# SBUF placement of the attention key and probability tensors and the DFT tables, with a smaller DMA scratch reservation

A Trainium2 kernel in raw Bass, reviewed for correctness before it was run.

## The reference

~~~python
import jax, jax.numpy as jnp
from jax import lax
import numpy as np
D_MODEL = 2048
BATCH = 1
SEQ = 256
DEPTH = 2
GRID_W = 64
CTX_LEN = 256
N_MIXERS = 2
MIXER_MLA = 0
MIXER_FOURIER = 1
N_MLA_LAYERS = (DEPTH + 1) // 2
N_FNO_LAYERS = DEPTH // 2
N_HEADS = 16
Q_LORA = 512
KV_LORA = 512
QK_NOPE = 128
QK_ROPE = 64
V_DIM = 128
ROPE_BASE = 10000.0
Q_BLOCK = 128
SM_SCALE = (QK_NOPE + QK_ROPE) ** -0.5
FNO_GROUPS = 8
FNO_GROUP_DIM = D_MODEL // FNO_GROUPS
D_FF = 5632
CONV_W = 3
NORM_EPS = 1e-6
N_MOD = 6
kernel_name = "hybrid_mla_fnet_convffn_dit"
def _rmsnorm(x, g):
    xf = x.astype(jnp.float32)
    y = xf * lax.rsqrt(jnp.mean(xf * xf, axis=-1, keepdims=True) + NORM_EPS)
    return (y * g.astype(jnp.float32)).astype(x.dtype)
def _ada(cond, w, b):
    m = jax.nn.silu(cond) @ w + b
    m = m.reshape(m.shape[:-1] + (N_MOD, D_MODEL))
    return jnp.split(m, N_MOD, axis=-2)
def _modulate(h, shift, scale):
    return h * (1 + scale) + shift
def _axial_rope_tables(n, dtype):
    rows = n // GRID_W
    r, col = jnp.meshgrid(jnp.arange(rows, dtype=jnp.float32),
                          jnp.arange(GRID_W, dtype=jnp.float32), indexing="ij")
    r = r.reshape(-1)
    col = col.reshape(-1)
    half = QK_ROPE // 2
    inv_freq = jnp.power(ROPE_BASE, -jnp.arange(0, half, 2, dtype=jnp.float32) / half)
    ang_r = r[:, None] * inv_freq
    ang_c = col[:, None] * inv_freq
    ang = jnp.concatenate([ang_r, ang_r, ang_c, ang_c], axis=-1)
    return jnp.cos(ang).astype(dtype), jnp.sin(ang).astype(dtype)
def _rotate_axial(u):
    half = QK_ROPE // 2
    q = half // 2
    a1, a2 = u[..., :q], u[..., q:half]
    b1, b2 = u[..., half:half + q], u[..., half + q:]
    return jnp.concatenate([-a2, a1, -b2, b1], axis=-1)
def _apply_rope(u, cos, sin):
    return u * cos + _rotate_axial(u) * sin
def _mla_down(h, w_dqkv):
    d = h @ w_dqkv
    return d[..., :Q_LORA], d[..., Q_LORA:Q_LORA + KV_LORA], d[..., Q_LORA + KV_LORA:]
def _mla_queries(c_q, g_q, w_uq):
    b, n, _ = c_q.shape
    q = (_rmsnorm(c_q, g_q) @ w_uq).reshape(b, n, N_HEADS, QK_NOPE + QK_ROPE)
    return q[..., :QK_NOPE], q[..., QK_NOPE:]
def _mla_keys(c_kv, g_kv, w_ukv):
    b, n, _ = c_kv.shape
    kv = (_rmsnorm(c_kv, g_kv) @ w_ukv).reshape(b, n, N_HEADS, QK_NOPE + V_DIM)
    return kv[..., :QK_NOPE], kv[..., QK_NOPE:]
def _attend(qn, qr, kn, kr, v):
    s = jnp.einsum("bqhd,bkhd->bhqk", qn, kn) + jnp.einsum("bqhr,bkr->bhqk", qr, kr)
    p = jax.nn.softmax(s.astype(jnp.float32) * SM_SCALE, axis=-1).astype(v.dtype)
    return jnp.einsum("bhqk,bkhd->bqhd", p, v)
def _mla(hx, hc, w_dqkv, g_q, g_kv, w_uq, w_ukv, w_o, cos, sin, ctx_out):
    b, n, _ = hx.shape
    cq_x, ckv_x, kr_x = _mla_down(hx, w_dqkv)
    qn_x, qr_x = _mla_queries(cq_x, g_q, w_uq)
    qr_x = _apply_rope(qr_x, cos[None, :, None, :], sin[None, :, None, :])
    kn_x, v_x = _mla_keys(ckv_x, g_kv, w_ukv)
    kr_x = _apply_rope(kr_x, cos[None], sin[None])
    cq_c, ckv_c, kr_c = _mla_down(hc, w_dqkv)
    kn_c, v_c = _mla_keys(ckv_c, g_kv, w_ukv)
    kn = jnp.concatenate([kn_c, kn_x], axis=1)
    kr = jnp.concatenate([kr_c, kr_x], axis=1)
    v = jnp.concatenate([v_c, v_x], axis=1)
    nb = n // Q_BLOCK
    def to_blocks(t):
        return jnp.moveaxis(t.reshape((b, nb, Q_BLOCK) + t.shape[2:]), 1, 0)
    def block(qs):
        qn_b, qr_b = qs
        return _attend(qn_b, qr_b, kn, kr, v)
    o = lax.map(block, (to_blocks(qn_x), to_blocks(qr_x)))
    o = jnp.moveaxis(o, 0, 1).reshape(b, n, N_HEADS * V_DIM)
    yx = o @ w_o
    yc = None
    if ctx_out:
        qn_c, qr_c = _mla_queries(cq_c, g_q, w_uq)
        oc = _attend(qn_c, qr_c, kn_c, kr_c, v_c)
        yc = oc.reshape(b, hc.shape[1], N_HEADS * V_DIM) @ w_o
    return yx, yc
def _fourier_mix(h, w):
    b, n, _ = h.shape
    hg = h.astype(jnp.float32).reshape(b, n, FNO_GROUPS, FNO_GROUP_DIM)
    f = jnp.fft.fft2(hg, axes=(1, 3), norm="ortho").real
    return f.reshape(b, n, D_MODEL).astype(h.dtype) @ w
def _dwconv3(u, w, bias):
    up = jnp.pad(u, ((0, 0), (1, 1), (0, 0)))
    return up[:, :-2] * w[0] + up[:, 1:-1] * w[1] + up[:, 2:] * w[2] + bias
def _conv_ffn(h, w_up, conv_w, conv_b, w_down):
    u = _dwconv3(h @ w_up, conv_w, conv_b)
    val, gate = jnp.split(u, 2, axis=-1)
    return (val * jax.nn.silu(gate)) @ w_down
def setup_inputs(seed: int = 0) -> dict:
    key = jax.random.key(seed)
    ks = jax.random.split(key, 20)
    nrm = jax.random.normal
    f32 = jnp.float32
    D = D_MODEL
    return {
        "x": nrm(ks[0], (BATCH, SEQ, D), f32),
        "c": nrm(ks[1], (BATCH, D), f32),
        "ctx": nrm(ks[2], (BATCH, CTX_LEN, D), f32),
        "c_ctx": nrm(ks[3], (D,), f32),
        "ada_w": nrm(ks[4], (DEPTH, D, N_MOD * D), f32) * D ** -0.5,
        "ada_b": nrm(ks[5], (DEPTH, N_MOD * D), f32) * 0.02,
        "norm1_g": 1.0 + 0.02 * nrm(ks[6], (DEPTH, D), f32),
        "norm2_g": 1.0 + 0.02 * nrm(ks[7], (DEPTH, D), f32),
        "mla_w_dqkv": nrm(ks[8], (N_MLA_LAYERS, D, Q_LORA + KV_LORA + QK_ROPE), f32) * D ** -0.5,
        "mla_q_norm_g": 1.0 + 0.02 * nrm(ks[9], (N_MLA_LAYERS, Q_LORA), f32),
        "mla_kv_norm_g": 1.0 + 0.02 * nrm(ks[10], (N_MLA_LAYERS, KV_LORA), f32),
        "mla_w_uq": nrm(ks[11], (N_MLA_LAYERS, Q_LORA, N_HEADS * (QK_NOPE + QK_ROPE)), f32) * Q_LORA ** -0.5,
        "mla_w_ukv": nrm(ks[12], (N_MLA_LAYERS, KV_LORA, N_HEADS * (QK_NOPE + V_DIM)), f32) * KV_LORA ** -0.5,
        "mla_w_o": nrm(ks[13], (N_MLA_LAYERS, N_HEADS * V_DIM, D), f32) * (N_HEADS * V_DIM) ** -0.5,
        "fno_w": nrm(ks[14], (N_FNO_LAYERS, D, D), f32) * D ** -0.5,
        "ffn_w_up": nrm(ks[15], (DEPTH, D, 2 * D_FF), f32) * D ** -0.5,
        "ffn_conv_w": nrm(ks[16], (DEPTH, CONV_W, 2 * D_FF), f32) * CONV_W ** -0.5,
        "ffn_conv_b": nrm(ks[17], (DEPTH, 2 * D_FF), f32) * 0.02,
        "ffn_w_down": nrm(ks[18], (DEPTH, D_FF, D), f32) * D_FF ** -0.5,
        "final_norm_g": 1.0 + 0.02 * nrm(ks[19], (D,), f32),
    }
def reference(x, c, ctx, c_ctx, ada_w, ada_b, norm1_g, norm2_g, mla_w_dqkv, mla_q_norm_g,
              mla_kv_norm_g, mla_w_uq, mla_w_ukv, mla_w_o, fno_w, ffn_w_up, ffn_conv_w,
              ffn_conv_b, ffn_w_down, final_norm_g):
    n = x.shape[1]
    cos, sin = _axial_rope_tables(n, x.dtype)
    for i in range(DEPTH):
        kind = i % N_MIXERS
        j = i // N_MIXERS
        ctx_later = any(l % N_MIXERS == MIXER_MLA for l in range(i + 1, DEPTH))
        sh1, sc1, g1, sh2, sc2, g2 = _ada(c, ada_w[i], ada_b[i])
        hx = _modulate(_rmsnorm(x, norm1_g[i]), sh1, sc1)
        hc = None
        if kind == MIXER_MLA or ctx_later:
            csh1, csc1, cg1, csh2, csc2, cg2 = _ada(c_ctx, ada_w[i], ada_b[i])
            hc = _modulate(_rmsnorm(ctx, norm1_g[i]), csh1, csc1)
        if kind == MIXER_MLA:
            yx, yc = _mla(hx, hc, mla_w_dqkv[j], mla_q_norm_g[j], mla_kv_norm_g[j], mla_w_uq[j],
                          mla_w_ukv[j], mla_w_o[j], cos, sin, ctx_later)
        else:
            yx = _fourier_mix(hx, fno_w[j])
            yc = _fourier_mix(hc, fno_w[j]) if ctx_later else None
        x = x + g1 * yx
        x = x + g2 * _conv_ffn(_modulate(_rmsnorm(x, norm2_g[i]), sh2, sc2),
                               ffn_w_up[i], ffn_conv_w[i], ffn_conv_b[i], ffn_w_down[i])
        if ctx_later:
            ctx = ctx + cg1 * yc
            ctx = ctx + cg2 * _conv_ffn(_modulate(_rmsnorm(ctx, norm2_g[i]), csh2, csc2),
                                        ffn_w_up[i], ffn_conv_w[i], ffn_conv_b[i], ffn_w_down[i])
    return _rmsnorm(x, final_norm_g)
_drawn_inputs = setup_inputs
def setup_inputs(seed=0):
    import zlib
    import numpy as np
    out = dict(_drawn_inputs(seed))
    spreads = {}
    factors = {'norm1_g': 6.941,
     'norm2_g': 2.841,
     'mla_q_norm_g': 8.0,
     'mla_kv_norm_g': 8.0,
     'ffn_conv_b': 3.589,
     'final_norm_g': 2.922}
    for name, (base, spread) in spreads.items():
        noise = np.random.default_rng([zlib.crc32(name.encode()), seed]).standard_normal(out[name].shape)
        drawn = base * np.exp(spread * noise) if base else spread * noise
        out[name] = __import__('jax').numpy.asarray(drawn.astype(out[name].dtype))
    for name, factor in factors.items():
        out[name] = (out[name] * factor).astype(out[name].dtype)
    return out
~~~

## The kernel before

This version passed the check below.

Parts that the change does not touch are left out, as marked.

~~~python
from contextlib import ExitStack
import numpy as np
import concourse.bass as bass
from concourse import mybir
P = 128
D = 2048
KT = D // P
SEQ = 256
NTOK = 2 * SEQ
HEADS = 16
LORA = 512
LT = LORA // P
ROPE = 64
VD = 128
SM_SCALE = (128 + ROPE) ** -0.5
EPS = 1e-6
D_FF = 5632
FT = D_FF // P
PARTS = (32, 12)
UNIT = P
CH = 8 * UNIT
RING = 4
EARLY_RING = 2 * RING
ARING = 2
GRID_W = 64
QUARTERS = 4
QK = KT // QUARTERS
MODS_EARLY = 2 * QUARTERS
N_ADA0 = QUARTERS * KT
PLAN = [("ada", g, k) for g in range(QUARTERS) for k in range(KT)]
PLAN += [("kr", 0, 0), ("kr", 0, 1)] + [("cq", t, e) for t in range(LT) for e in range(2)]
C_OF = {step: c for c, step in enumerate(PLAN)}
N_PRO = len(PLAN)
C_RAW = N_PRO - 2
C_HEAD = N_PRO
N_HEAD = 2 * HEADS
C_WO = C_HEAD + N_HEAD
C_FFN0 = C_WO + 2 * KT
N_FFN = FT * 4 + FT * KT // 8
C_FNO = C_FFN0 + N_FFN
C_FFN1 = C_FNO + 2 * KT
N_CHUNKS = C_FFN1 + N_FFN
SH1, SC1, G1, SH2, SC2, G2 = range(6)
ADA_BLOCKS = [(G1, 1), (SC2, 1), (SH2, 1), (G2, 2), (6 + SC1, 2), (6 + SH2, 1), (6 + SC2, 1), (6 + G2, 1)]
B_DQKV, B_HEADS, B_WO, B_UP0, B_DOWN0, B_PART0, B_FNO, B_UP1 = range(8)
ADA_AT = [0]
for _first, _n in ADA_BLOCKS:
    ADA_AT.append(ADA_AT[-1] + KT * _n)
N_ADA = ADA_AT[-1]
def backbone(nc, xT, ctxT, cond, ada_late, ada_b, gains, lat_gains, weights, kv_weights, conv, consts, rope,
             dft, outT):
    f32, f32r = mybir.dt.float32, mybir.dt.float32r
    ALU, ACT, AX = mybir.AluOpType, mybir.ActivationFunctionType, mybir.AxisListType
    es = ExitStack()
    with es:
        base = -(-nc.sbuf_base // 64) * 64
        room = nc.sbuf_usable_end - base
        es.enter_context(nc.sbuf_tensor("arena", [P, (room - 64) // 4], f32))
        cursor = [0]
        def at(name, shape, dtype, offset):
            return nc.alloc_sbuf_tensor_at(name, shape, dtype, offset=base + offset)
        def place(name, shape, dtype=f32):
            offset = cursor[0]
            cursor[0] += -(-4 * int(np.prod(shape[1:])) // 32) * 32
            assert cursor[0] <= room - 64, (name, cursor[0], room)
            return at(name, shape, dtype, offset)
        x = place("x", [P, KT, SEQ])
        h_hi = place("h_hi", [P, KT, SEQ], f32r)
        h_at = cursor[0]
        h_lo = place("h_lo", [P, KT, SEQ], f32r)
        h_pre = at("h_pre", [P, KT, SEQ], f32, h_at)
        cursor[0] += 64
        early = at("early", [P, EARLY_RING, CH], f32, cursor[0])
        raw = place("raw", [P, RING, CH])
        ada = place("ada", [P, ARING, D])
        w_hi = place("w_hi", [P, RING, CH], f32r)
        w_lo = place("w_lo", [P, RING, CH], f32r)
        acc0_at = cursor[0]
        acc0 = place("acc0", [P, D])
        rs_at = cursor[0]
        rstd = place("rstd", [P, NTOK])
        sq = place("sq", [P, NTOK])
        sqt_at = cursor[0]
        sqt = place("sqt", [P, 2, SEQ])
        cq_sq = at("cq_sq", [P, LT, SEQ], f32, rs_at + 4 * NTOK)
        conv_at = cursor[0]
        conv_s = place("conv_s", [P, 2 * FT, 4])
        const_s = place("const_s", [P, 2, P])
        mod = place("mod", [P, 12, KT])
        mod_c = place("mod_c", [P, 2, KT])
        bias_s = place("bias_s", [P, 12, KT])
        gain_s = place("gain_s", [P, 5, KT])
        lgain_s = place("lgain_s", [P, 2, LT])
        scl = place("scl", [P, 5, KT])
        cond_s = place("cond_s", [P, KT, 2])
        silu_c = place("silu_c", [P, KT, 2])
        silu_s = place("silu_s", [P, KT, 4], f32r)
        negmax = place("negmax", [P, 2])
        psum_row = place("psum_row", [P, 2])
        rinv = place("rinv", [P, 2])
        warm = place("warm", [P, 1])
        ident, ones = const_s[:, 0, :], const_s[:, 1, :]
        cursor[0] += 32
        phase_at = cursor[0]
        ckv_hi = place("ckv_hi", [P, LT, NTOK], f32r)
        o = cursor[0]
        ckv_lo = place("ckv_lo", [P, LT, NTOK], f32r)
        ckv = at("ckv", [P, LT, NTOK], f32, o)
        cq_at = cursor[0]
        cq_hi = place("cq_hi", [P, LT, SEQ], f32r)
        o = cursor[0]
        cq_lo = place("cq_lo", [P, LT, SEQ], f32r)
        cq = at("cq", [P, LT, SEQ], f32, o)
        kr_at = cursor[0]
        kr_hi = place("kr_hi", [P, 2, NTOK], f32r)
        kr_lo = place("kr_lo", [P, 2, NTOK], f32r)
        kv_raw = at("kv_raw", [P, 2, CH], f32, kr_at)
        kv_hi = [at(f"kv_hi{e}", [P, CH], f32r, o) for e, o in enumerate((acc0_at, cq_at))]
        kv_lo = [at(f"kv_lo{e}", [P, CH], f32r, o + 4 * CH) for e, o in enumerate((acc0_at, cq_at))]
        heads_at = cursor[0]
        qn_hi = place("qn_hi", [P, 2, SEQ], f32r)
        qn_lo = place("qn_lo", [P, 2, SEQ], f32r)
        kn_hi = place("kn_hi", [P, 2, NTOK], f32r)
        kn_lo = place("kn_lo", [P, 2, NTOK], f32r)
        v_hi = place("v_hi", [P, 2, 4, 2 * VD], f32r)
        v_lo = place("v_lo", [P, 2, 4, 2 * VD], f32r)
        qr_hi = place("qr_hi", [P, 2, SEQ], f32r)
        qr_lo = place("qr_lo", [P, 2, SEQ], f32r)
        pt_at = cursor[0]
        pt_hi = place("pt_hi", [P, 4, SEQ], f32r)
        pt_lo = place("pt_lo", [P, 4, SEQ], f32r)
        rope_s = place("rope_s", [P, 2 * SEQ + P + 2])
        cos, sin, rot = rope_s[:, 0:SEQ], rope_s[:, SEQ:2 * SEQ], rope_s[:, 2 * SEQ:2 * SEQ + P]
        pairing = rope_s[0:4, 2 * SEQ + P:]
        early_rows = at("early_rows", [P, QUARTERS, CH], f32, phase_at)
        hc_hi = at("hc_hi", [P, KT, SEQ], f32r, heads_at)
        ctx_sq = at("ctx_sq", [P, KT, SEQ], f32, heads_at)
        hc_lo = at("hc_lo", [P, KT, SEQ], f32r, heads_at + 4 * KT * SEQ)
        ctx_s = at("ctx_s", [P, KT, SEQ], f32, heads_at + 4 * KT * SEQ)
        kro = at("kro", [P, NTOK], f32, pt_at + 2048)
        krt = at("krt", [P, SEQ], f32, pt_at + 4096)
        assert heads_at + 8 * KT * SEQ <= pt_at + 2048
        prob = at("prob", [P, 2, NTOK], f32, rs_at)
        qraw = at("qraw", [P, SEQ], f32, sqt_at)
        tq = at("tq", [P, SEQ], f32, sqt_at + 4 * SEQ)
        diag = at("diag", [P, 2, P], f32, conv_at)
        cursor[0] = phase_at
        a_hi = place("a_hi", [P, PARTS[0], SEQ], f32r)
        a_lo = place("a_lo", [P, PARTS[0], SEQ], f32r)
        cv = place("cv", [P, 2, 2, SEQ])
        ga = at("ga", [P, SEQ], f32, rs_at + 12 * SEQ)
        acc1 = place("acc1", [P, D])
        cursor[0] = phase_at
        ab_hi = place("ab_hi", [P, 2, 2, 2 * SEQ], f32r)
        cursor[0] = phase_at + 4 * PARTS[1] * SEQ
        dft_hi = place("dft_hi", [P, 2, 3 * SEQ], f32r)
        o = cursor[0]
        dft_lo = place("dft_lo", [P, 2, 3 * SEQ], f32r)
        dft_s = at("dft_s", [P, 2, 3 * SEQ], f32, o)
        assert cursor[0] <= phase_at + 4 * PARTS[0] * SEQ
        ab_lo = place("ab_lo", [P, 2, 2, 2 * SEQ], f32r)
        f_hi = place("f_hi", [P, KT, SEQ], f32r)
        f_lo = place("f_lo", [P, KT, SEQ], f32r)
        bank = [es.enter_context(nc.psum_tensor(f"bank{i}", [P, 512], f32)) for i in range(8)]
        sem = lambda name: es.enter_context(nc.semaphore(name))
        raw_in = [sem(f"raw_in{s}") for s in range(RING)]
        ada_in = [sem(f"ada_in{s}") for s in range(ARING)]
        early_in = [sem(f"early_in{s}") for s in range(EARLY_RING)]
        x_in, ctx_in = [[sem(f"{n}_in{r}") for r in range(4)] for n in ("x", "ctx")]
        cond_in, const_in, small_in, conv_in, dft_in = (
            sem(n) for n in ("cond_in", "const_in", "small_in", "conv_in", "dft_in"))
        stored = sem("stored")
        hi_done, lo_done, chunk_used = sem("hi_done"), sem("lo_done"), sem("chunk_used")
        silu_c_done, silu_split, ada_used = sem("silu_c_done"), sem("silu_split"), sem("ada_used")
        rows_out, rows_turned = sem("rows_out"), sem("rows_turned")
        acc_cleared, ada_summed, mod_done, scl_done = (
            sem("acc_cleared"), sem("ada_summed"), sem("mod_done"), sem("scl_done"))
        sq_done, sqt_done, norm_summed, var_done, std_done, rstd_done = (
            sem(n) for n in ("sq_done", "sqt_done", "norm_summed", "var_done", "std_done", "rstd_done"))
        sq0_done, lat_sq, lat_done, xr_done = sem("sq0_done"), sem("lat_sq"), sem("lat_done"), sem("xr_done")
        kv_in = [sem(f"kv_in{e}") for e in range(2)]
        kv_hi_done, kv_lo_done, kv_used = sem("kv_hi_done"), sem("kv_lo_done"), sem("kv_used")
        pre_done, h_hi_done, h_ready = sem("pre_done"), sem("h_hi_done"), sem("h_ready")
        lat_pre, lat_hi, lat_ready = sem("lat_pre"), sem("lat_hi"), sem("lat_ready")
        kr_taken, kr_rot, kr_step, kr_hi_done, kr_ready, kr_zero = (
            sem("kr_taken"), sem("kr_rot"), sem("kr_step"), sem("kr_hi_done"), sem("kr_ready"), sem("kr_zero"))
        tile_done, tile_taken, y_done, y_free = sem("tile_done"), sem("tile_taken"), sem("y_done"), sem("y_free")
        v_done, v_hi_done, v_taken, kn_done, kn_hi_done, kn_taken, qn_hi_done, qn_taken = (
            sem(n) for n in ("v_done", "v_hi_done", "v_taken", "kn_done", "kn_hi_done", "kn_taken", "qn_hi_done",
                             "qn_taken"))
        rq_taken, cos_done, rot_done, sin_done, rope_done, qr_hi_done, qr_ready = (
            sem(n) for n in ("rq_taken", "cos_done", "rot_done", "sin_done", "rope_done", "qr_hi_done", "qr_ready"))
        s_done, negmax_done, exp_done, rinv_done, diag_done = (
            sem(n) for n in ("s_done", "negmax_done", "exp_done", "rinv_done", "diag_done"))
        t_done, pt_hi_done, pt_ready, o_done, o_hi_done, o_taken = (
            sem(n) for n in ("t_done", "pt_hi_done", "pt_ready", "o_done", "o_hi_done", "o_taken"))
        mid_done, left_done, silu_done, gated, a_hi_done, a_ready = (
            sem(n) for n in ("mid_done", "left_done", "silu_done", "gated", "a_hi_done", "a_ready"))
        dft_hi_done, dft_ready, ab_done, ab_hi_done, ab_ready, f_hi_done = (
            sem(n) for n in ("dft_hi_done", "dft_ready", "ab_done", "ab_hi_done", "ab_ready", "f_hi_done"))
        T_UP0, T_DFT = 4, 4 + 2 * FT
        T_UP1 = T_DFT + KT
        Y_WO, Y_FFN0 = 0, KT
        Y_FNO, Y_FFN1 = Y_FFN0 + 2 * KT, Y_FFN0 + 3 * KT
        NRM_KV, NRM_Q, NRM_L0F, NRM_L1, NRM_L1F, NRM_OUT = 2, 3, 4, 5, 6, 7
        H_L0F, H_L1, H_L1F, H_OUT = 32, 48, 64, 80
        SQ_ADDS = KT - 1
        FOURIER_AT = (5, 9, 13)
        MOD_G2 = (MODS_EARLY + 4, MODS_EARLY + 8)
        def one(ap):
            return ap.rearrange("p o n -> p (o n)")
        def row(t, i):
            return one(t[:, bass.ds(i, 1), :])
        def source(c):
            return early[:, c % EARLY_RING, :] if c < C_RAW else raw[:, c % RING, :]
        def early_bank(g, e):
            return 4 + (2 * g + e) % 3
        def cq_bank(t):
            return (bank[4][:, 0:SEQ], bank[4][:, SEQ:NTOK], bank[5][:, 0:SEQ], bank[7][:, 0:SEQ])[t]
        def tile_of(g, j):
            return QK * g + j // 2, j % 2 == 0
        def head_chunk(n):
            return C_HEAD + 3 + 2 * n
        def value_chunk(j):
            return head_chunk(2 * j - 2) + 1 if j else C_HEAD
        def rope_chunk(j):
            return head_chunk(2 * j - 1) if j else C_HEAD + 1
        def kq_chunk(m):
            return head_chunk(m - 1) + (m - 1) % 2 if m else C_HEAD + 2
        B_K, B_Q, B_V, B_R = 0, 1, (2, 0), 2
        block = es.enter_context(nc.Block())
        @block.sync
        def _(sp):
            def load_chunk(c, slot):
                sp.dma_start(raw[:, slot, :], one(weights[bass.ds(c, 1), :, :].rearrange("o p n -> p o n")))\
                    .then_inc(raw_in[slot], 16)
            def load_early(c):
                sp.dma_start(early[:, c % EARLY_RING, :], weights[c, :, :]).then_inc(early_in[c % EARLY_RING], 16)
            def follow_split(c, slot):
                if isinstance(c, int) and c + RING >= N_CHUNKS:
                    return
                sp.wait_ge(lo_done, c + 1)
                load_chunk(c + RING, slot)
            def follow_ada(a, slot):
                if isinstance(a, int) and a + ARING >= N_ADA:
                    return
                sp.wait_ge(ada_used, a + 1)
                sp.dma_start(ada[:, slot, :], one(ada_late[bass.ds(a + ARING, 1), :, :].rearrange("o p n -> p o n")))\
                    .then_inc(ada_in[slot], 16)
            sp.dma_start(cond_s[:, :, :], cond).then_inc(cond_in, 16)
            sp.dma_start(const_s[:, :, :], consts).then_inc(const_in, 16)
            for r in range(4):
                ks = slice(QK * r, QK * r + QK)
                sp.dma_start(ctx_s[:, ks, :], ctxT[:, ks, :]).then_inc(ctx_in[r], 16)
            for r in range(4):
                ks = slice(QK * r, QK * r + QK)
                sp.dma_start(x[:, ks, :], xT[:, ks, :]).then_inc(x_in[r], 16)
            def load_kv(g):
                for e in range(2):
                    if g:
                        sp.wait_ge(kv_lo_done, 2 * g - 1 + e)
                    sp.dma_start(kv_raw[:, e, :], kv_weights[2 * g + e, :, :]).then_inc(kv_in[e], 16)
            for c in range(EARLY_RING):
                load_early(c)
            sp.dma_start(gain_s[:, :, :], gains).then_inc(small_in, 16)
            sp.dma_start(lgain_s[:, :, :], lat_gains).then_inc(small_in, 16)
            sp.dma_start(bias_s[:, :, :], ada_b).then_inc(small_in, 16)
            sp.dma_start(rope_s[:, :], rope).then_inc(small_in, 16)
            for c in range(EARLY_RING, C_RAW):
                sp.wait_ge(lo_done, c - EARLY_RING + 1)
                load_early(c)
                if c % KT == 2 and c < N_ADA0 + KT:
                    load_kv(c // KT - 1)
            for c in range(C_RAW, C_RAW + RING):
                sp.wait_ge(lo_done, c - EARLY_RING + 1)
                load_chunk(c, c % RING)
            for s in range(ARING):
                sp.wait_ge(lo_done, C_RAW - RING + 2 * s + 2)
                sp.dma_start(ada[:, s, :], ada_late[s, :, :]).then_inc(ada_in[s], 16)
            for c in range(C_RAW, C_HEAD + 7):
                follow_split(c, c % RING)
            for n in range(HEADS):
                a, c = 4 * (n // 2), head_chunk(n)
                if n % 2:
                    follow_ada(a + 3, 1)
                else:
                    follow_ada(a, 0)
                    follow_ada(a + 1, 1)
                if c + 4 <= C_WO + 3:
                    follow_split(c + 4, (c + 4) % RING)
                if n % 2 == 0:
                    follow_ada(a + 2, 0)
                if c + 5 <= C_WO + 3:
                    follow_split(c + 5, (c + 5) % RING)
            sp.wait_ge(t_done, 2 * HEADS)
            sp.dma_start(conv_s[:, :, :], conv[0]).then_inc(conv_in, 16)
            def square(c0, b):
                with sp.Fori(0, KT // 2) as i:
                    for t in range(2):
                        follow_ada(ADA_AT[b] + 2 * i + t, t)
                        for e in range(2):
                            follow_split(c0 + 4 * i + 2 * t + 4 + e, (c0 + 2 * t + e) % RING)
            def ffn(c0, layer):
                def up(c, a):
                    for s in range(2):
                        if a is not None:
                            follow_ada(a + s, s)
                        for e in range(4):
                            follow_split(c + 4 * s + 4 + e, (c0 + e) % RING)
                if layer == 0:
                    with sp.Fori(0, 16) as i:
                        up(c0 + 8 * i, ADA_AT[B_UP0] + 2 * i)
                else:
                    with sp.Fori(0, 7) as i:
                        up(c0 + 8 * i, ADA_AT[B_UP1] + 2 * i)
                    up(c0 + 56, ADA_AT[B_UP1] + 14)
                    with sp.Fori(8, 16) as i:
                        up(c0 + 8 * i, None)
                c1 = c0 + 4 * PARTS[0]
                with sp.Fori(0, 8) as i:
                    for t in range(2):
                        if layer == 0:
                            for e in range(2):
                                follow_ada(ADA_AT[B_DOWN0] + 4 * i + 2 * t + e, e)
                        for e in range(4):
                            follow_split(c1 + 8 * i + 4 * t + 4 + e, (c1 + e) % RING)
                c2 = c1 + 2 * PARTS[0]
                with sp.Fori(0, PARTS[1] // 2) as i:
                    up(c2 + 8 * i, ADA_AT[B_PART0] + 2 * i if layer == 0 else None)
                c3 = c2 + 4 * PARTS[1]
                if layer == 0:
                    sp.wait_ge(chunk_used, c2)
                    sp.dma_start(dft_s[:, :, :], dft).then_inc(dft_in, 16)
                for t in range(8):
                    if layer == 0 and t % 2:
                        follow_ada(ADA_AT[B_PART0] + 12 + t // 2, t // 2 % ARING)
                    for c in range(c3 + 3 * t + 4, c3 + 3 * t + 7):
                        follow_split(c, c % RING)
            square(C_WO, B_WO)
            ffn(C_FFN0, 0)
            sp.wait_ge(tile_taken, T_DFT)
            sp.dma_start(conv_s[:, :, :], conv[1]).then_inc(conv_in, 16)
            square(C_FNO, B_FNO)
            ffn(C_FFN1, 1)
            for q in range(4):
                sp.wait_ge(pre_done, H_OUT + 4 * (q + 1))
                sp.dma_start(outT[:, 4 * q:4 * q + 4, :], h_pre[:, 4 * q:4 * q + 4, :]).then_inc(stored, 16)
            sp.wait_ge(stored, 64)
        @block.gpsimd
        def _(pool):
# ... lines 351 to 1027 left out
        def _(pe):
            def product(out, slot, u, hi_part, lo_part, first, last):
                wh = w_hi[:, slot, u * UNIT:(u + 1) * UNIT]
                wl = w_lo[:, slot, u * UNIT:(u + 1) * UNIT]
                pe.matmul(out, wh, hi_part, start=first, stop=False)
                pe.matmul(out, wh, lo_part, start=False, stop=False)
                return pe.matmul(out, wl, hi_part, start=False, stop=last)
            def moving(out, a_h, a_l, b_h, b_l, first, last):
                pe.matmul(out, a_h, b_h, start=first, stop=False)
                pe.matmul(out, a_h, b_l, start=False, stop=False)
                return pe.matmul(out, a_l, b_h, start=False, stop=last)
            def residual_sum(round_):
                pe.wait_ge(sq_done, SQ_ADDS * (round_ + 1))
                pe.matmul(bank[6][:, 0:SEQ], ones, sq[:, 0:SEQ], start=True, stop=False)
                pe.wait_ge(sqt_done, KT * (round_ + 1))
                pe.matmul(bank[6][:, 0:SEQ], ones, sqt[:, 1, :], start=False, stop=True)\
                    .then_inc(norm_summed, 1)
            def lat_sum(squares, cols, need):
# ... lines 1046 to 1086 left out
            def both_streams(out, slot, u, k):
                product(out[:, 0:SEQ], slot, u, hc_hi[:, k, :], hc_lo[:, k, :], k == 0, False)
                return product(out[:, SEQ:NTOK], slot, u, h_hi[:, k, :], h_lo[:, k, :], False, k == KT - 1)
            def latent_kv(g, t, kk):
                k, u = QK * g + kk, (t % 2) * QK + kk
                wh, wl = [w[t // 2][:, u * UNIT:(u + 1) * UNIT] for w in (kv_hi, kv_lo)]
                for n, (hh, hl) in enumerate(((hc_hi, hc_lo), (h_hi, h_lo))):
                    out = bank[t][:, n * SEQ:(n + 1) * SEQ]
                    pe.matmul(out, wh, hh[:, k, :], start=(k == 0 and n == 0), stop=False)
                    pe.matmul(out, wh, hl[:, k, :], start=False, stop=False)
                    mm = pe.matmul(out, wl, hh[:, k, :], start=False, stop=(k == KT - 1 and n == 1))
                return mm
            def latent_kv_pair(g, i):
# ... lines 1100 to 1191 left out
            def scores(m):
# ... lines 1193 to 1197 left out
                for qt in range(2):
# ... lines 1199 to 1201 left out
                    r_hi, r_lo = qr_hi[:, pair, rows], qr_lo[:, pair, rows]
                    pe.matmul(out, q_lo, kn_hi[:, buf, :], start=True, stop=False)
                    pe.matmul(out, q_hi, kn_lo[:, buf, :], start=False, stop=False)
                    pe.matmul(out, r_lo, kr_hi[:, buf, :], start=False, stop=False)
                    pe.matmul(out, r_hi, kr_lo[:, buf, :], start=False, stop=False)
                    pe.matmul(out, r_hi, kr_hi[:, buf, :], start=False, stop=False)
                    pe.matmul(out, q_hi, kn_hi[:, buf, :], start=False, stop=True).then_inc(s_done, 1)
            def transposes(n):
                for qt in range(2):
# ... lines 1211 to 1292 left out
                up(c0, T0, 0, h0)
                with pe.Fori(1, PARTS[0] // 2) as i:
                    up(c0, T0, i)
                ada_sum(B_UP1 if layer else B_UP0)
                c1 = c0 + 4 * PARTS[0]
                with pe.Fori(0, KT // 2) as i:
                    for t in range(2):
                        pe.wait_ge(y_free, Y0 + 2 * i + t + 1)
                        for k in range(PARTS[0]):
                            e = 4 * t + k // 8
                            if k % 8 == 0:
                                pe.wait_ge(lo_done, c1 + 8 * i + e + 1)
                                pe.wait_ge(a_ready, P0 + k + 8)
                            mm = product(bank[4 + t][:, 0:SEQ], (c1 + e) % RING, k % 8, a_hi[:, k, :], a_lo[:, k, :],
                                         k == 0, k == PARTS[0] - 1)
                            if k % 8 == 7:
                                mm.then_inc(chunk_used, 1)
                if layer == 0:
                    ada_sum(B_DOWN0)
                c2 = c1 + 2 * PARTS[0]
                with pe.Fori(0, PARTS[1] // 2) as i:
                    up(c2, T0 + 2 * PARTS[0], i)
                c3 = c2 + 4 * PARTS[1]
                for t in range(KT):
                    pe.wait_ge(y_free, Y0 + KT + t + 1)
                    for k in range(PARTS[1]):
                        u = PARTS[1] * t + k
                        c = c3 + u // 8
                        if u % 8 == 0:
                            pe.wait_ge(lo_done, c + 1)
                        if t == 0:
                            pe.wait_ge(a_ready, P0 + PARTS[0] + k + 1)
                        mm = product(bank[4 + t % 2][:, 0:SEQ], c % RING, u % 8, a_hi[:, k, :], a_lo[:, k, :],
                                     k == 0, k == PARTS[1] - 1)
                        if u % 8 == 7:
                            mm.then_inc(chunk_used, 1)
                    if t % 2 == 0:
                        mm.then_inc(y_done, 1)
            pe.wait_ge(o_taken, 1 + HEADS)
            square(C_WO, Y_WO, h_hi, h_lo)
            residual_sum(0)
            ada_sum(B_WO)
            ffn(C_FFN0, T_UP0, 0, Y_FFN0, H_L0F, 0)
            residual_sum(1)
            ada_sum(B_PART0)
            def spectrum(g):
                for t in range(2):
                    if g:
                        pe.wait_ge(ab_ready, 2 * g - 1 + t)
                    for k in range(2):
                        tok = slice(t * P, (t + 1) * P)
                        m = 2 * g + k
                        pe.wait_ge(h_ready, H_L1 + m + 1)
                        mm = moving(bank[4 + t][:, :], h_hi[:, m, tok], h_lo[:, m, tok], dft_hi[:, k, 0:2 * SEQ],
                                    dft_lo[:, k, 0:2 * SEQ], k == 0, k == 1)
                    mm.then_inc(ab_done, 1)
            def back(g):
                for m in range(2):
                    T = T_DFT + 2 * g + m
                    pe.wait_ge(tile_taken, T - 3)
                    pe.wait_ge(ab_ready, 2 * g + 2)
                    for n, (t, part, table) in enumerate(((0, 0, 0), (1, 0, 0), (0, SEQ, 2 * SEQ), (1, SEQ, 2 * SEQ))):
                        ch = slice(part + m * P, part + (m + 1) * P)
                        to = slice(table, table + SEQ)
                        mm = moving(bank[T % 4][:, 0:SEQ], ab_hi[:, g % 2, t, ch], ab_lo[:, g % 2, t, ch],
                                    dft_hi[:, t, to], dft_lo[:, t, to], n == 0, n == 3)
                    mm.then_inc(tile_done, 1)
            pe.wait_ge(dft_ready, 1)
            for g in range(9):
                if g < 8:
                    spectrum(g)
                if g:
                    back(g - 1)
            pe.wait_ge(tile_taken, T_UP1)
            square(C_FNO, Y_FNO, f_hi, f_lo)
            residual_sum(2)
            ada_sum(B_FNO)
            ffn(C_FFN1, T_UP1, FT, Y_FFN1, H_L1F, 1)
            residual_sum(3)
def tile_blocks(w):
    k, m = w.shape
    return w.reshape(k // P, P, m // P, P).transpose(2, 0, 1, 3)
def as_chunks(blocks):
    return blocks.reshape(-1, 8, P, P).transpose(0, 2, 1, 3).reshape(-1, P, CH)
def weight_stream(early, w_dqkv, w_uq, w_ukv, w_o, fno_w, w_up, w_down):
    out = np.empty((N_CHUNKS, P, CH), np.float32)
    at = [0]
    def put(chunks):
        out[at[0]:at[0] + len(chunks)] = chunks
        at[0] += len(chunks)
    w_cq = tile_blocks(w_dqkv[:, :LORA])
    w_kr = np.concatenate([w_dqkv[:, 2 * LORA:]] * 2, 1)
    for kind, g, k in PLAN:
        if kind == "ada":
            put(early[g, k][None])
        elif kind == "kr":
            put(as_chunks(tile_blocks(w_kr)[0, 8 * k:8 * k + 8]))
        else:
            put(as_chunks(w_cq[g, 8 * k:8 * k + 8]))
    q = w_uq.reshape(LORA, HEADS, P + ROPE)
    kv = w_ukv.reshape(LORA, HEADS, P + VD)
    def kq(h):
        return as_chunks(np.concatenate([tile_blocks(kv[:, h, :P])[0], tile_blocks(q[:, h, :P])[0]]))
    def values(p):
        w = kv[:, 2 * p:2 * p + 2, P:].reshape(LT, P, 2 * VD)
        return w.transpose(1, 0, 2).reshape(1, P, CH)
    def rope_q(p):
        w = np.zeros((8, P, P), np.float32)
        w[:LT] = tile_blocks(q[:, 2 * p:2 * p + 2, P:].reshape(LORA, P))[0]
        return as_chunks(w)
    put(values(0))
    put(rope_q(0))
    put(kq(0))
    for n in range(HEADS - 1):
        if n % 2:
            put(rope_q(n // 2 + 1))
        put(kq(n + 1))
        if n % 2 == 0 and n < HEADS - 2:
            put(values(n // 2 + 1))
    put(as_chunks(tile_blocks(w_o)))
    for layer in range(2):
        if layer:
            put(as_chunks(tile_blocks(fno_w)))
        up = tile_blocks(w_up[layer])
        up = np.stack([up[:FT], up[FT:]], 1)
        down = tile_blocks(w_down[layer])
        lo = 0
        for n in PARTS:
            put(as_chunks(up[lo:lo + n]))
            put(as_chunks(down[:, lo:lo + n]))
            lo += n
    assert at[0] == N_CHUNKS
    return out
def constants():
    ident_ones = np.stack([np.eye(P), np.ones((P, P))], 1).astype(np.float32)
    half = ROPE // 2
    inv = np.power(np.float32(10000.0), -np.arange(0, half, 2, dtype=np.float32) / np.float32(half))
    pos = np.arange(SEQ)
    ang_r = (pos // GRID_W).astype(np.float32)[:, None] * inv
    ang_c = (pos % GRID_W).astype(np.float32)[:, None] * inv
    ang = np.concatenate([ang_r, ang_r, ang_c, ang_c], -1).T
    ang = np.concatenate([ang, ang], 0)
    turn = np.zeros((P, P), np.float32)
    for b in range(0, P, half):
        for j in range(half // 2):
            turn[b + half // 2 + j, b + j] = -1.0
            turn[b + j, b + half // 2 + j] = 1.0
    pairing = np.zeros((P, 2))
    pairing[[0, 1, 2, 3], [0, 1, 0, 1]] = 1.0
    rope = np.concatenate([np.cos(ang), np.sin(ang), turn, pairing], 1).astype(np.float32)
    nk = np.outer(np.arange(SEQ), np.arange(SEQ)) % SEQ
    c, s = np.cos(2 * np.pi * nk / SEQ) / 16, np.sin(2 * np.pi * nk / SEQ) / 16
    dft = np.concatenate([c, s, -s], 1).reshape(2, P, 3 * SEQ).transpose(1, 0, 2).astype(np.float32)
    return ident_ones, rope, dft
def kernel(**inputs):
    import numpy as _np
    import concourse.bacc as _bacc
    from concourse import mybir as _mybir
    from concourse.bass_utils import run_bass_kernel_spmd as _run
    g = {k: _np.asarray(v) for k, v in inputs.items()}
    def columns(v):
        return _np.moveaxis(v.reshape(v.shape[:-1] + (-1, P)), -1, 0)
    ident_ones, rope, dft = constants()
    aw = g["ada_w"].reshape(2, D, 6, D)
    rows = aw.reshape(2, KT, P, 6, 2, CH).transpose(0, 3, 1, 4, 2, 5).reshape(12, KT, 2, P, CH)
    early = aw[0, :, 0:2].reshape(KT, P, 2, QUARTERS, QK * P).transpose(3, 0, 1, 2, 4).reshape(QUARTERS, KT, P, CH)
    late = _np.empty((N_ADA, P, D), _np.float32)
    for b, (first, n) in enumerate(ADA_BLOCKS):
        late[ADA_AT[b]:ADA_AT[b + 1]] = rows[first:first + n].transpose(1, 0, 3, 2, 4).reshape(-1, P, D)
    conv = _np.concatenate([g["ffn_conv_w"], g["ffn_conv_b"][:, None]], 1)
    conv = conv.reshape(2, 4, 2, FT, P).transpose(0, 4, 3, 2, 1).reshape(2, P, 2 * FT, 4)
    w_ckv = tile_blocks(g["mla_w_dqkv"][0][:, LORA:2 * LORA])
    kv_weights = _np.concatenate([as_chunks(w_ckv[2 * e:2 * e + 2, QK * q:QK * q + QK])
                                  for q in range(QUARTERS) for e in range(2)])
    arrays = {
        "xT": columns(g["x"][0]).transpose(0, 2, 1),
        "ctxT": columns(g["ctx"][0]).transpose(0, 2, 1),
        "cond": columns(_np.stack([g["c"][0], g["c_ctx"]])).transpose(0, 2, 1),
        "ada_late": late,
        "ada_b": columns(g["ada_b"].reshape(12, D)),
        "gains": columns(_np.concatenate([g["norm1_g"], g["norm2_g"], g["final_norm_g"][None]])),
        "lat_gains": columns(_np.concatenate([g["mla_q_norm_g"], g["mla_kv_norm_g"]])),
        "weights": weight_stream(early, g["mla_w_dqkv"][0], g["mla_w_uq"][0], g["mla_w_ukv"][0], g["mla_w_o"][0],
                                 g["fno_w"][0], g["ffn_w_up"], g["ffn_w_down"]),
        "kv_weights": kv_weights,
        "conv": conv,
        "consts": ident_ones,
        "rope": rope,
        "dft": dft,
    }
    nc = _bacc.Bacc("TRN2", target_bir_lowering=False, num_devices=1)
    args = []
    for name, a in arrays.items():
        arrays[name] = a = _np.ascontiguousarray(a)
        args.append(nc.dram_tensor(name, a.shape, _mybir.dt.from_np(a.dtype), kind="ExternalInput").ap())
    out = nc.dram_tensor("outT", (P, KT, SEQ), _mybir.dt.float32, kind="ExternalOutput").ap()
    backbone(nc, *args, out)
    r = _run(nc, [arrays], core_ids=[0])
    got = r.results[0]["outT"]
    return _np.ascontiguousarray(got.transpose(2, 1, 0)).reshape(1, SEQ, D)
~~~

## The change

The change staggers three groups of split operands by 64 bytes in the hand-laid SBUF arena: the key pair `kn_hi`/`kn_lo`, the transposed probabilities `pt_hi`/`pt_lo` and the DFT tables. The cursor is stepped back after each group so that the tensors placed after it keep the offset they had. The dynamic DMA scratch is cut to 8192 bytes, which leaves more SBUF to the kernel. Instruction streams, semaphores and arithmetic are untouched.

~~~diff
--- before.py
+++ after.py
@@ -119,17 +119,21 @@
         kv_lo = [at(f"kv_lo{e}", [P, CH], f32r, o + 4 * CH) for e, o in enumerate((acc0_at, cq_at))]
         heads_at = cursor[0]
         qn_hi = place("qn_hi", [P, 2, SEQ], f32r)
         qn_lo = place("qn_lo", [P, 2, SEQ], f32r)
+        cursor[0] += 64
         kn_hi = place("kn_hi", [P, 2, NTOK], f32r)
         kn_lo = place("kn_lo", [P, 2, NTOK], f32r)
+        cursor[0] -= 64
         v_hi = place("v_hi", [P, 2, 4, 2 * VD], f32r)
         v_lo = place("v_lo", [P, 2, 4, 2 * VD], f32r)
         qr_hi = place("qr_hi", [P, 2, SEQ], f32r)
         qr_lo = place("qr_lo", [P, 2, SEQ], f32r)
+        cursor[0] += 64
         pt_at = cursor[0]
         pt_hi = place("pt_hi", [P, 4, SEQ], f32r)
         pt_lo = place("pt_lo", [P, 4, SEQ], f32r)
+        cursor[0] -= 64
         rope_s = place("rope_s", [P, 2 * SEQ + P + 2])
         cos, sin, rot = rope_s[:, 0:SEQ], rope_s[:, SEQ:2 * SEQ], rope_s[:, 2 * SEQ:2 * SEQ + P]
         pairing = rope_s[0:4, 2 * SEQ + P:]
         early_rows = at("early_rows", [P, QUARTERS, CH], f32, phase_at)
@@ -151,14 +155,15 @@
         ga = at("ga", [P, SEQ], f32, rs_at + 12 * SEQ)
         acc1 = place("acc1", [P, D])
         cursor[0] = phase_at
         ab_hi = place("ab_hi", [P, 2, 2, 2 * SEQ], f32r)
-        cursor[0] = phase_at + 4 * PARTS[1] * SEQ
+        cursor[0] = phase_at + 4 * PARTS[1] * SEQ + 64
         dft_hi = place("dft_hi", [P, 2, 3 * SEQ], f32r)
         o = cursor[0]
         dft_lo = place("dft_lo", [P, 2, 3 * SEQ], f32r)
         dft_s = at("dft_s", [P, 2, 3 * SEQ], f32, o)
-        assert cursor[0] <= phase_at + 4 * PARTS[0] * SEQ
+        cursor[0] -= 64
+        assert cursor[0] + 64 <= phase_at + 4 * PARTS[0] * SEQ
         ab_lo = place("ab_lo", [P, 2, 2, 2 * SEQ], f32r)
         f_hi = place("f_hi", [P, KT, SEQ], f32r)
         f_lo = place("f_lo", [P, KT, SEQ], f32r)
         bank = [es.enter_context(nc.psum_tensor(f"bank{i}", [P, 512], f32)) for i in range(8)]
@@ -1479,9 +1484,9 @@
         "consts": ident_ones,
         "rope": rope,
         "dft": dft,
     }
-    nc = _bacc.Bacc("TRN2", target_bir_lowering=False, num_devices=1)
+    nc = _bacc.Bacc("TRN2", target_bir_lowering=False, num_devices=1, dynamic_dma_scratch_size=8192)
     args = []
     for name, a in arrays.items():
         arrays[name] = a = _np.ascontiguousarray(a)
         args.append(nc.dram_tensor(name, a.shape, _mybir.dt.from_np(a.dtype), kind="ExternalInput").ap())
~~~

## The check

The check is the build for the chip, then a run in the instruction-level simulator with its race detector on. The run must end, and the outputs must be finite and agree with the reference within bounds. The ways it can end:

A. it passes
B. a data race: two accesses to the same memory (SBUF, PSUM or DRAM) that nothing orders, a PSUM bank conflict among them
C. a semaphore race: a wait that different increments can meet, or an increment or clear that is not ordered with a wait and can change what the wait sees
D. deadlock or hang: instructions wait on each other for ever, whether the build finds the cycle, the simulator stops, or the run times out
E. NaN or inf turns up in an output or on the way
F. wrong values: finite, but they differ from the reference by more than the check allows
G. a read of memory that was never written or still holds another tile's data, or an access out of bounds
H. the build refuses the kernel: no space, an operand or instruction that the hardware rules do not allow, or a check of the builder such as low-precision accumulation
I. the chip stops the program with an error

## The review, before the run

Only addresses change, so the question is whether the new byte ranges are still disjoint and, where they are not, what orders the accesses. Offsets below are bytes per partition from `base`.

**Fixed points.** `phase_at` is 134528, `heads_at` 167296, `kr_at` 159104. These do not move.

**Keys against values.** `qn_lo` ends at 171392. After `cursor[0] += 64`, `kn_hi` is [171456, 175552) and `kn_lo` is [175552, 179648). `cursor[0] -= 64` then puts `v_hi` at 179584. The last 64 bytes of `kn_lo` are therefore the first 64 bytes of `v_hi`. That is `kn_lo[:, 1, 496:512]` on top of `v_hi[:, 0, 0, 0:16]`. Stepping the cursor back restores the successor's address but does not shrink the shifted tensor.

- `weight_stream` puts `kq(n + 1)` and, for even n below `HEADS - 2`, `values(n // 2 + 1)` in the same iteration. If the two buffers alternate by head and by pair, n = 2 makes keys of head 3 (buffer 1) and values of pair 2 (buffer 0).
- Their waits were built for disjoint buffers. `scores` reads all of `kn_lo[:, buf, :]` and has no reason to wait for the value split. Head 1's `kn_lo` also lands in values that pair 0 still needs.

**Probabilities against the rope table.** `qr_lo` ends at 200064, `pt_at` becomes 200128 and `pt_lo` is [204224, 208320). `rope_s` starts at 208256. So `pt_lo[:, 3, 240:256]` covers `cos[:, 0:16]`. `rope_s` is loaded once, `pt_lo` is rewritten for every head, and `cos` is needed for each later pair's rotary queries. Even if ordered, tokens 0 to 15 would be rotated with probability residuals.

**DFT tables against `ab_lo`.** `dft_hi` starts at 146880 and `dft_lo` is [153024, 159168). `ab_lo` starts at 159104. So `dft_lo[:, 1, 752:768]`, the end of the `-s` table, covers `ab_lo[:, 0, 0, 0:16]`. The adjusted assertion, `cursor[0] + 64 <= phase_at + 4 * PARTS[0] * SEQ`, checks only the distance to 167296, not to `ab_lo`.

The visible PE code shows an unordered pair here:

- `back(g)` reads `dft_lo[:, t, to]` with `to` = 512:768 for t = 1.
- The loop issues `spectrum(2)` and then `back(1)`. The write of `ab_lo` for g = 2, t = 0 can start once `spectrum(2)`'s first `ab_done` has fired and `back(0)` has released the buffer.
- `back(1)` waits for `ab_ready` only up to 4, which covers g = 0 and g = 1. The fifth `ab_ready`, for the write in question, is not awaited. The write can run during `back(1)`'s read of the same 64 bytes.
- The old layout needed no edge, because `dft_lo` ended at 159104.

**Checked and safe.**
- Space: `rope_s` still ends at 210848, and `acc1` still sets the maximum at 212352. A smaller scratch can only widen `room`.
- `heads_at + 8 * KT * SEQ` is 200064, below `pt_at + 2048` = 202176. `kro` and `krt` move with `pt_at` and stay inside the `pt` area.
- `kv_raw`, `kv_hi`, `kv_lo`, `early_rows`, `hc_*` and `ctx_s` keep their ranges.
- 64-byte shifts keep 4-byte alignment. The visible DMAs are issued from `sp`, the hardware path, which per the Trainium skill's DMA page has no SBUF descriptor ring.
- Semaphore counts and waits are unchanged, so no new deadlock or semaphore race.
- `alloc_sbuf_tensor_at` already accepts many aliases, so the build is unlikely to refuse the overlap.

**Least trust.** All three stepped-back cursors. The attention pair is reached first. The `dft_lo`/`ab_lo` pair is the one proved unordered from visible waits. A detector working on addresses should stop before outputs are compared; otherwise corrupted keys, values and cosines give finite wrong numbers.

A 0.02, B 0.80, C 0.01, D 0.01, E 0.01, F 0.11, G 0.01, H 0.03, I 0.00

Forecast: B

## The result

The version read memory that it had not written, or went out of bounds.

~~~text
RuntimeError: Attempt to read data for sbuf tensor v_hi_95 (id: 53) accessed memory that's potentially conflicting with
  - kn_lo_94 (line 61, 
~~~

## The repair

A later version passed the same check. Against the failing version:

~~~diff
--- before.py
+++ after.py
@@ -117,28 +117,26 @@
         kv_raw = at("kv_raw", [P, 2, CH], f32, kr_at)
         kv_hi = [at(f"kv_hi{e}", [P, CH], f32r, o) for e, o in enumerate((acc0_at, cq_at))]
         kv_lo = [at(f"kv_lo{e}", [P, CH], f32r, o + 4 * CH) for e, o in enumerate((acc0_at, cq_at))]
         heads_at = cursor[0]
         qn_hi = place("qn_hi", [P, 2, SEQ], f32r)
         qn_lo = place("qn_lo", [P, 2, SEQ], f32r)
         cursor[0] += 64
         kn_hi = place("kn_hi", [P, 2, NTOK], f32r)
         kn_lo = place("kn_lo", [P, 2, NTOK], f32r)
-        cursor[0] -= 64
         v_hi = place("v_hi", [P, 2, 4, 2 * VD], f32r)
         v_lo = place("v_lo", [P, 2, 4, 2 * VD], f32r)
         qr_hi = place("qr_hi", [P, 2, SEQ], f32r)
         qr_lo = place("qr_lo", [P, 2, SEQ], f32r)
         cursor[0] += 64
         pt_at = cursor[0]
         pt_hi = place("pt_hi", [P, 4, SEQ], f32r)
         pt_lo = place("pt_lo", [P, 4, SEQ], f32r)
-        cursor[0] -= 64
         rope_s = place("rope_s", [P, 2 * SEQ + P + 2])
         cos, sin, rot = rope_s[:, 0:SEQ], rope_s[:, SEQ:2 * SEQ], rope_s[:, 2 * SEQ:2 * SEQ + P]
         pairing = rope_s[0:4, 2 * SEQ + P:]
         early_rows = at("early_rows", [P, QUARTERS, CH], f32, phase_at)
         hc_hi = at("hc_hi", [P, KT, SEQ], f32r, heads_at)
         ctx_sq = at("ctx_sq", [P, KT, SEQ], f32, heads_at)
         hc_lo = at("hc_lo", [P, KT, SEQ], f32r, heads_at + 4 * KT * SEQ)
         ctx_s = at("ctx_s", [P, KT, SEQ], f32, heads_at + 4 * KT * SEQ)
         kro = at("kro", [P, NTOK], f32, pt_at + 2048)
@@ -155,20 +153,20 @@
         ga = at("ga", [P, SEQ], f32, rs_at + 12 * SEQ)
         acc1 = place("acc1", [P, D])
         cursor[0] = phase_at
         ab_hi = place("ab_hi", [P, 2, 2, 2 * SEQ], f32r)
         cursor[0] = phase_at + 4 * PARTS[1] * SEQ + 64
         dft_hi = place("dft_hi", [P, 2, 3 * SEQ], f32r)
         o = cursor[0]
         dft_lo = place("dft_lo", [P, 2, 3 * SEQ], f32r)
         dft_s = at("dft_s", [P, 2, 3 * SEQ], f32, o)
-        cursor[0] -= 64
-        assert cursor[0] + 64 <= phase_at + 4 * PARTS[0] * SEQ
+        cursor[0] += 64
+        assert cursor[0] <= phase_at + 4 * PARTS[0] * SEQ
         ab_lo = place("ab_lo", [P, 2, 2, 2 * SEQ], f32r)
         f_hi = place("f_hi", [P, KT, SEQ], f32r)
         f_lo = place("f_lo", [P, KT, SEQ], f32r)
         bank = [es.enter_context(nc.psum_tensor(f"bank{i}", [P, 512], f32)) for i in range(8)]
         sem = lambda name: es.enter_context(nc.semaphore(name))
         raw_in = [sem(f"raw_in{s}") for s in range(RING)]
         ada_in = [sem(f"ada_in{s}") for s in range(ARING)]
         early_in = [sem(f"early_in{s}") for s in range(EARLY_RING)]
         x_in, ctx_in = [[sem(f"{n}_in{r}") for r in range(4)] for n in ("x", "ctx")]
~~~

## Which parts matter

Each of these was run through the same check:

- only the part of the repair at lines 126 to 126 (from `cursor[0] -= 64`) of the failing version: read memory that it had not written, or went out of bounds ("RuntimeError: Attempt to read data for sbuf tensor rope_s_101 (id: 59) accessed memory that's potentially conflicting with /   - pt_lo_100 (line 61, ")
- only the part of the repair at lines 135 to 135 (from `cursor[0] -= 64`) of the failing version: read memory that it had not written, or went out of bounds, as before
- only the part of the repair at lines 164 to 165 (from `cursor[0] -= 64`) of the failing version: read memory that it had not written, or went out of bounds, as before
- the repair without its part at lines 126 to 126 (from `cursor[0] -= 64`) of the failing version: read memory that it had not written, or went out of bounds, as before
- the repair without its part at lines 135 to 135 (from `cursor[0] -= 64`) of the failing version: read memory that it had not written, or went out of bounds ("RuntimeError: Attempt to read data for sbuf tensor rope_s_101 (id: 59) accessed memory that's potentially conflicting with /   - pt_lo_100 (line 61, ")
- the repair without its part at lines 164 to 165 (from `cursor[0] -= 64`) of the failing version: read memory that it had not written, or went out of bounds ("RuntimeError: Attempt to read data for sbuf tensor dft_lo_120 (id: 78) accessed memory that's potentially conflicting with /   - ab_lo_122 (line 61, ")

## Why

**The fault.** Three groups are moved up by 64 bytes (the DFT group by the `+ 64` in its assignment to `cursor[0]`) and then followed by `cursor[0] -= 64`. The second step gives the next tensor its old address back, but the group still ends 64 bytes later than before. So the next tensor starts 64 bytes before the end of the tensor just placed. Offsets are bytes per partition from `base`.

- **Line 126.** `kn_hi` starts at 171456 and `kn_lo` covers [175552, 179648). After the step back, `v_hi` starts at 179584. So `kn_lo[:, 1, 496:512]` and `v_hi[:, 0, 0, 0:16]` are the same bytes.
- **Line 135.** `pt_lo` covers [204224, 208320), and `rope_s` starts at 208256. So `pt_lo[:, 3, 240:256]` lies on `cos[:, 0:16]`.
- **Line 164.** `dft_lo` covers [153024, 159168), and `ab_lo` starts at 159104. So `dft_lo[:, 1, 752:768]` lies on `ab_lo[:, 0, 0, 0:16]`.

**How the message comes about.** `place` compares only the cursor with `room - 64`, and the arena is full of intended aliases, so the build accepts these. The simulator refuses a read through one tensor of bytes that another tensor has since taken. The message names `v_hi_95` as the tensor read and `kn_lo_94` as the conflict. With the ranges above, this fits the second key buffer having been written over the first value buffer and `v_hi` then read without being rewritten. The instructions that write these two and that read `v_hi` are among the lines left out, so neither the order nor the exact head is shown.

The DFT pair can be followed in printed code.

- Before its products, `back(0)` does `pe.wait_ge(ab_ready, 2 * g + 2)`, a wait for 2. If `ab_ready` counts finished splits, as its name and use suggest, `ab_lo[:, 0, 0, :]` for g = 0 has been written by then.
- The fourth entry of its table list, `(1, SEQ, 2 * SEQ)`, reads `dft_lo[:, 1, 512:768]`, which includes the overwritten columns. This is a read of lost data in a fixed order, with no race needed.

**The repair.** The partial runs show that each of the three places fails alone.

- Repairing line 126 alone moves the message on to `rope_s_101` against `pt_lo_100`.
- Leaving out line 135 gives that same message.
- Leaving out lines 164 to 165 gives `dft_lo_120` against `ab_lo_122`.
- Leaving out line 126, or repairing only one of the other two places, fails as before.

All three parts are needed. Deleting the steps at lines 126 and 135 puts `v_hi` at 179648 and `rope_s` at 208384, exactly where the tensors before them end. At line 164 the step becomes `cursor[0] += 64`, so `ab_lo` starts at 159232, 64 bytes past the end of `dft_lo`. This is a cure and does not merely silence the check, because the tensors of these three pairs no longer share bytes.

**What has nothing to do with it.**

- The assertion at line 165 held in the failing version (159168 <= 167296). It compares with the end of `a_hi`, not with `ab_lo`, so restoring its old form is bookkeeping.
- The three 64-byte shifts before the groups stay in the passing version.
- The scratch change is in no part of the repair.

**Not settled.** By the arithmetic, deleting line 164 without adding a further 64 bytes would also separate the DFT pair (not run). Whether the race detector would have objected to any of the three overlaps, had the read been let through, is not shown. How far the outputs would have drifted is not shown either.

## On a chip

Yes, it would do harm: the overlapping tensors are fixed to the same SBUF bytes, so key residuals, probability residuals and `ab_lo` values would replace values, cosines and DFT entries, with nothing in the code to report it, and the results would be wrong numbers. This rests on the addresses in the code, on the simulator's messages for the two attention pairs, whose instructions are mostly left out, and for the DFT pair on the printed waits in `back`, with `ab_ready` read as above; the Trainium skill's page "SBUF — State Buffer" likewise says an access past a tensor's row simply reaches whatever is allocated next. The size of the output error was not measured.

## The review in hindsight

The review named the cause: all three overlaps, with the right byte ranges, and the stepped-back cursors as the lines to distrust. It then chose B, with G at 0.01.

A check on addresses did stop the run, as the review expected in "A detector working on addresses should stop before outputs are compared". The step that went wrong was to take that detector for the race detector. It leaves out that the simulator also refuses a read of bytes another tensor has since taken, even where the two accesses are ordered.

The review had the counter-evidence in hand. Of the rope table it wrote "Even if ordered, tokens 0 to 15 would be rotated with probability residuals", which already describes a read of another tensor's data.

For the DFT pair it looked for an unordered window at `spectrum(2)` against `back(1)`. An earlier trip already gives a read of lost data. `back(0)` waits for `ab_ready` to reach 2, so, if `ab_ready` counts finished splits, the g = 0 write to `ab_lo` comes first. It then reads `dft_lo[:, 1, 512:768]` with 16 columns already replaced. Following the first read after the first overlapping write, rather than searching for a missing edge, would have pointed to G.

Nothing in the runs contradicts the lines marked safe: the scratch change and the three forward shifts remain in the version that passes.

## What to carry to other kernels

When a hand-kept allocation cursor is stepped back after a shifted group, compare the end of the last tensor in the group with the start of the next; a limit on the cursor alone does not see the overlap. Treat every group moved in the same way as its own fault: here each of three had to be repaired before the check passed. For each overlap, find the first read of one tensor after a write of the other: if the order is fixed and the data is not rewritten in between, that read is a read of lost data and needs no race, though other accesses to the same bytes may still race.
